# Moving the gab projection and its decay/beta chain into the retention phase, with a later retention score step and an explicit activation-table preload

A Trainium2 kernel in raw Bass, reviewed for correctness before it was run.

## The reference

~~~python
import jax, jax.numpy as jnp
from jax import lax
import numpy as np
import jax
import jax.numpy as jnp
D_MODEL = 2048
BATCH = 1
SEQ = 256
DEPTH = 1
N_META = 16
SB_HEADS = 8
SB_HEAD_DIM = D_MODEL // 16
SB_WIDTH = SB_HEADS * SB_HEAD_DIM
POOL_WINDOWS = (2, 4, 8, 16)
POOL_GROUPS = len(POOL_WINDOWS)
POOL_WIDTH = D_MODEL // 2
POOL_GROUP_DIM = POOL_WIDTH // POOL_GROUPS
Q_BLOCK = 128
RMS_EPS = 1e-6
IN_SIZES = (SB_WIDTH, SB_WIDTH, SB_WIDTH, SB_WIDTH, POOL_WIDTH, POOL_WIDTH, D_MODEL, D_MODEL)
IN_COLS = sum(IN_SIZES)
def rmsnorm(x, gain):
    xf = x.astype(jnp.float32)
    y = xf * lax.rsqrt(jnp.mean(xf * xf, axis=-1, keepdims=True) + RMS_EPS)
    return (y * gain.astype(jnp.float32)).astype(x.dtype)
def stick_breaking_block(q_blk, k_pre, v_pre, q0):
    nq = q_blk.shape[1]
    nk = k_pre.shape[1]
    z = jnp.einsum('bqhd,bkhd->bhqk', q_blk.astype(jnp.float32), k_pre.astype(jnp.float32)) * (SB_HEAD_DIM ** -0.5)
    qpos = q0 + jnp.arange(nq)
    kpos = jnp.arange(nk)
    causal = kpos[None, :] < qpos[:, None]
    log_1m_beta = jnp.where(causal, jax.nn.log_sigmoid(-z), 0.0)
    between = lax.cumsum(log_1m_beta, axis=3, reverse=True) - log_1m_beta
    a = jnp.where(causal, jnp.exp(jax.nn.log_sigmoid(z) + between), 0.0)
    o = jnp.einsum('bhqk,bkhd->bqhd', a, v_pre.astype(jnp.float32))
    return o
def stick_breaking_attention(q, k, v):
    L = q.shape[1]
    bounds = [(0, N_META)] + [(s, min(s + Q_BLOCK, L)) for s in range(N_META, L, Q_BLOCK)]
    outs = [stick_breaking_block(q[:, s:e], k[:, :e], v[:, :e], s) for (s, e) in bounds]
    return jnp.concatenate(outs, axis=1)
def multiscale_pool(u):
    L = u.shape[1]
    wmax = max(POOL_WINDOWS)
    c = jnp.cumsum(jnp.pad(u, ((0, 0), (wmax, 0), (0, 0))), axis=1)
    steps = jnp.arange(1, L + 1, dtype=jnp.float32)[None, :, None]
    outs = []
    for g, w in enumerate(POOL_WINDOWS):
        sl = slice(g * POOL_GROUP_DIM, (g + 1) * POOL_GROUP_DIM)
        win_sum = c[:, wmax:, sl] - c[:, wmax - w:wmax - w + L, sl]
        cnt = jnp.minimum(steps, float(w))
        outs.append(win_sum / cnt - u[:, :, sl])
    return jnp.stack(outs, axis=2)
def hybrid_layer(x, gain, w_in, pool_w, pool_scale, w_attn_up, w_pool_up, w_out):
    B, L, _ = x.shape
    h = rmsnorm(x, gain)
    zin = h @ w_in.astype(h.dtype)
    cuts = np.cumsum(IN_SIZES)[:-1].tolist()
    q, k, v, g_attn, u, g_pool, m_attn, m_pool = jnp.split(zin, cuts, axis=-1)
    q = q.reshape(B, L, SB_HEADS, SB_HEAD_DIM)
    k = k.reshape(B, L, SB_HEADS, SB_HEAD_DIM)
    v = v.reshape(B, L, SB_HEADS, SB_HEAD_DIM)
    o_attn = stick_breaking_attention(q, k, v).reshape(B, L, SB_WIDTH)
    o_attn = (o_attn * jax.nn.silu(g_attn.astype(jnp.float32))).astype(x.dtype)
    y_attn = o_attn @ w_attn_up.astype(x.dtype)
    pooled = multiscale_pool(u.astype(jnp.float32))
    mixed = jnp.einsum('blgc,gcd->blgd', pooled, pool_w.astype(jnp.float32)).reshape(B, L, POOL_WIDTH)
    o_pool = (mixed * pool_scale.astype(jnp.float32) * jax.nn.silu(g_pool.astype(jnp.float32))).astype(x.dtype)
    y_pool = o_pool @ w_pool_up.astype(x.dtype)
    merged = jax.nn.sigmoid(m_attn) * y_attn + jax.nn.sigmoid(m_pool) * y_pool
    return x + merged @ w_out.astype(x.dtype)
def first_inputs(seed: int = 0) -> dict:
    key = jax.random.key(seed)
    ks = jax.random.split(key, 10)
    f32 = jnp.float32
    x = jax.random.normal(ks[0], (BATCH, SEQ, D_MODEL), f32)
    meta_tokens = jax.random.normal(ks[1], (N_META, D_MODEL), f32)
    norm_gain = 1.0 + 0.02 * jax.random.normal(ks[2], (DEPTH, D_MODEL), f32)
    w_in = jax.random.normal(ks[3], (DEPTH, D_MODEL, IN_COLS), f32) * D_MODEL ** -0.5
    pool_w = jax.random.normal(ks[4], (DEPTH, POOL_GROUPS, POOL_GROUP_DIM, POOL_GROUP_DIM), f32) * POOL_GROUP_DIM ** -0.5
    pool_scale = 1.0 + 0.1 * jax.random.normal(ks[5], (DEPTH, POOL_WIDTH), f32)
    w_attn_up = jax.random.normal(ks[6], (DEPTH, SB_WIDTH, D_MODEL), f32) * SB_WIDTH ** -0.5
    w_pool_up = jax.random.normal(ks[7], (DEPTH, POOL_WIDTH, D_MODEL), f32) * POOL_WIDTH ** -0.5
    w_out = jax.random.normal(ks[8], (DEPTH, D_MODEL, D_MODEL), f32) * D_MODEL ** -0.5
    final_gain = 1.0 + 0.02 * jax.random.normal(ks[9], (D_MODEL,), f32)
    return {"x": x, "meta_tokens": meta_tokens, "norm_gain": norm_gain, "w_in": w_in,
            "pool_w": pool_w, "pool_scale": pool_scale, "w_attn_up": w_attn_up,
            "w_pool_up": w_pool_up, "w_out": w_out, "final_gain": final_gain}
def first_block(x, meta_tokens, norm_gain, w_in, pool_w, pool_scale, w_attn_up, w_pool_up, w_out, final_gain):
    B = x.shape[0]
    meta = jnp.broadcast_to(meta_tokens.astype(x.dtype)[None], (B, N_META, x.shape[2]))
    hs = jnp.concatenate([meta, x], axis=1)
    for layer in range(DEPTH):
        hs = hybrid_layer(hs, norm_gain[layer], w_in[layer], pool_w[layer], pool_scale[layer],
                          w_attn_up[layer], w_pool_up[layer], w_out[layer])
    return rmsnorm(hs, final_gain)[:, N_META:]
CHUNK = 64
RET_HEADS = 8
RET_DK = D_MODEL // 16
RET_DV = D_MODEL // RET_HEADS
GDN_HEADS = 16
GDN_DK = D_MODEL // GDN_HEADS
GDN_DV = D_MODEL // GDN_HEADS
CONV_K = 4
XATTN_HEADS = 4
XATTN_DH = D_MODEL // XATTN_HEADS
MEM_TOKENS = 256
D_FF = 4 * D_MODEL
ROPE_THETA = 10000.0
NORM_EPS = 1e-6
GDN_QKV = 2 * GDN_HEADS * GDN_DK + GDN_HEADS * GDN_DV
IN_SPLITS = (RET_HEADS * RET_DK, RET_HEADS * RET_DK, RET_HEADS * RET_DV, RET_HEADS * RET_DV,
             GDN_QKV, GDN_HEADS, GDN_HEADS, GDN_HEADS * GDN_DV, D_MODEL, D_MODEL)
IN_WIDTH = sum(IN_SPLITS)
def rms_norm(x, g):
    xf = x.astype(jnp.float32)
    y = xf * lax.rsqrt(jnp.mean(xf * xf, axis=-1, keepdims=True) + NORM_EPS)
    return (y * g.astype(jnp.float32)).astype(x.dtype)
def l2_normalize(t):
    return t * lax.rsqrt(jnp.sum(t * t, axis=-1, keepdims=True) + 1e-6)
def rope(t, positions):
    d = t.shape[-1]
    inv_freq = 1.0 / (ROPE_THETA ** (jnp.arange(0, d, 2, dtype=jnp.float32) / d))
    ang = positions.astype(jnp.float32)[..., None] * inv_freq
    cos = jnp.cos(ang)[:, :, None, :]
    sin = jnp.sin(ang)[:, :, None, :]
    t1, t2 = t[..., : d // 2], t[..., d // 2:]
    return jnp.concatenate([t1 * cos - t2 * sin, t1 * sin + t2 * cos], axis=-1)
def to_chunks(t):
    b, s, h, d = t.shape
    return t.reshape(b, s // CHUNK, CHUNK, h, d).transpose(1, 0, 3, 2, 4)
def from_chunks(t):
    n, b, h, c, d = t.shape
    return t.transpose(1, 0, 3, 2, 4).reshape(b, n * c, h, d)
def causal_conv(t, w):
    c = t.shape[-1]
    return lax.conv_general_dilated(
        t, w.astype(t.dtype)[:, None, :], window_strides=(1,),
        padding=[(CONV_K - 1, 0)], dimension_numbers=("NWC", "WIO", "NWC"),
        feature_group_count=c)
def retention_chunked(q, k, v):
    b, _, h, dk = q.shape
    dv = v.shape[-1]
    idx = jnp.arange(CHUNK, dtype=jnp.float32)
    log_gamma = jnp.log1p(-jnp.exp2(-5.0 - jnp.arange(RET_HEADS, dtype=jnp.float32)))
    intra_decay = jnp.exp(log_gamma[:, None, None] * jnp.abs(idx[:, None] - idx[None, :]))
    q_decay = jnp.exp(log_gamma[:, None] * (idx + 1.0))[:, :, None]
    k_decay = jnp.exp(log_gamma[:, None] * (CHUNK - 1.0 - idx))[:, :, None]
    chunk_decay = jnp.exp(log_gamma * CHUNK)[:, None, None]
    def step(state, xs):
        q_i, k_i, v_i = xs
        scores = jnp.einsum("bhid,bhjd->bhij", q_i, k_i) * intra_decay
        o = (jnp.einsum("bhij,bhje->bhie", scores, v_i)
             + jnp.einsum("bhid,bhde->bhie", q_i * q_decay, state))
        state = state * chunk_decay + jnp.einsum("bhjd,bhje->bhde", k_i * k_decay, v_i)
        return state, o
    s0 = jnp.zeros((b, h, dk, dv), jnp.float32)
    _, o = lax.scan(step, s0, (to_chunks(q), to_chunks(k), to_chunks(v)))
    return from_chunks(o)
def gated_delta_chunked(q, k, v, g, beta):
    b, _, h, dk = q.shape
    dv = v.shape[-1]
    qc, kc, vc = to_chunks(q), to_chunks(k), to_chunks(v)
    gc = to_chunks(g[..., None])[..., 0]
    bc = to_chunks(beta[..., None])
    cum_g = jnp.cumsum(gc, axis=-1)
    causal = jnp.tril(jnp.ones((CHUNK, CHUNK), dtype=bool))
    strict = jnp.tril(jnp.ones((CHUNK, CHUNK), dtype=bool), -1)
    decay = jnp.exp(jnp.where(causal, cum_g[..., :, None] - cum_g[..., None, :], -jnp.inf))
    kb = kc * bc
    eye = jnp.eye(CHUNK, dtype=jnp.float32)
    m = jnp.where(strict, jnp.einsum("nbhid,nbhjd->nbhij", kb, kc) * decay, 0.0)
    t = lax.linalg.triangular_solve(eye + m, jnp.broadcast_to(eye, m.shape),
                                    left_side=True, lower=True, unit_diagonal=True)
    u = t @ (vc * bc)
    w = t @ (kb * jnp.exp(cum_g)[..., None])
    qk = jnp.einsum("nbhid,nbhjd->nbhij", qc, kc) * decay
    def step(state, xs):
        q_i, k_i, u_i, w_i, g_i, qk_i = xs
        v_new = u_i - w_i @ state
        o = (q_i * jnp.exp(g_i)[..., None]) @ state + qk_i @ v_new
        g_last = g_i[..., -1:]
        state = (state * jnp.exp(g_last)[..., None]
                 + jnp.einsum("bhcd,bhce->bhde", k_i * jnp.exp(g_last - g_i)[..., None], v_new))
        return state, o
    s0 = jnp.zeros((b, h, dk, dv), jnp.float32)
    _, o = lax.scan(step, s0, (qc, kc, u, w, cum_g, qk))
    return from_chunks(o)
def hybrid_mixer(h, positions, w_in, conv_w, a_log, dt_bias, ret_gn_g, gdn_norm_g, w_out):
    f32 = jnp.float32
    b, s, _ = h.shape
    proj = h @ w_in
    (rq, rk, rv, rg, gqkv, ga, gb, gz, gate_a, gate_b) = jnp.split(
        proj, np.cumsum(IN_SPLITS)[:-1].tolist(), axis=-1)
    rq = rope(rq.astype(f32).reshape(b, s, RET_HEADS, RET_DK), positions)
    rk = rope(rk.astype(f32).reshape(b, s, RET_HEADS, RET_DK), positions) * (RET_DK ** -0.5)
    rv = rv.astype(f32).reshape(b, s, RET_HEADS, RET_DV)
    yr = retention_chunked(rq, rk, rv)
    mu = jnp.mean(yr, axis=-1, keepdims=True)
    var = jnp.mean(jnp.square(yr - mu), axis=-1, keepdims=True)
    yr = (yr - mu) * lax.rsqrt(var + 1e-5) * ret_gn_g.astype(f32).reshape(RET_HEADS, RET_DV)
    yr = jax.nn.silu(rg.astype(f32)) * yr.reshape(b, s, RET_HEADS * RET_DV)
    gqkv = jax.nn.silu(causal_conv(gqkv, conv_w)).astype(f32)
    gq, gk, gv = jnp.split(gqkv, [GDN_HEADS * GDN_DK, 2 * GDN_HEADS * GDN_DK], axis=-1)
    gq = l2_normalize(gq.reshape(b, s, GDN_HEADS, GDN_DK)) * (GDN_DK ** -0.5)
    gk = l2_normalize(gk.reshape(b, s, GDN_HEADS, GDN_DK))
    gv = gv.reshape(b, s, GDN_HEADS, GDN_DV)
    beta = jax.nn.sigmoid(gb.astype(f32))
    log_a = -jnp.exp(a_log.astype(f32)) * jax.nn.softplus(ga.astype(f32) + dt_bias.astype(f32))
    yg = gated_delta_chunked(gq, gk, gv, log_a, beta)
    yg = yg * lax.rsqrt(jnp.mean(yg * yg, axis=-1, keepdims=True) + NORM_EPS) * gdn_norm_g.astype(f32)
    yg = jax.nn.silu(gz.astype(f32)) * yg.reshape(b, s, GDN_HEADS * GDN_DV)
    merged = jax.nn.sigmoid(gate_a.astype(f32)) * yr + jax.nn.sigmoid(gate_b.astype(f32)) * yg
    return merged.astype(h.dtype) @ w_out
def cross_attention(h, mem_n, w_q, w_kv, w_o):
    f32 = jnp.float32
    b, s, _ = h.shape
    q = (h @ w_q).reshape(b, s, XATTN_HEADS, XATTN_DH).astype(f32)
    k, v = jnp.split(mem_n @ w_kv, 2, axis=-1)
    k = k.reshape(b, -1, XATTN_HEADS, XATTN_DH).astype(f32)
    v = v.reshape(b, -1, XATTN_HEADS, XATTN_DH).astype(f32)
    scores = jnp.einsum("bshd,bmhd->bhsm", q, k) * (XATTN_DH ** -0.5)
    p = jax.nn.softmax(scores, axis=-1)
    o = jnp.einsum("bhsm,bmhd->bshd", p, v).reshape(b, s, D_MODEL).astype(h.dtype)
    return o @ w_o
def second_inputs(seed: int = 0) -> dict:
    key = jax.random.key(seed)
    ks = jax.random.split(key, 24)
    f32 = jnp.float32
    def dense(k, shape, fan_in):
        return jax.random.normal(k, shape, f32) * (fan_in ** -0.5)
    def gain(k, shape):
        return 1.0 + 0.02 * jax.random.normal(k, shape, f32)
    dt = jnp.exp(jax.random.uniform(ks[5], (DEPTH, GDN_HEADS), f32)
                 * (jnp.log(0.1) - jnp.log(0.001)) + jnp.log(0.001))
    return {
        "x": jax.random.normal(ks[0], (BATCH, SEQ, D_MODEL), f32),
        "mem": jax.random.normal(ks[1], (BATCH, MEM_TOKENS, D_MODEL), f32),
        "positions": jnp.broadcast_to(jnp.arange(SEQ, dtype=jnp.int32), (BATCH, SEQ)),
        "norm_mix_g": gain(ks[2], (DEPTH, D_MODEL)),
        "w_in": dense(ks[3], (DEPTH, D_MODEL, IN_WIDTH), D_MODEL),
        "conv_w": dense(ks[4], (DEPTH, CONV_K, GDN_QKV), CONV_K),
        "gdn_a_log": jnp.log(jax.random.uniform(ks[6], (DEPTH, GDN_HEADS), f32, 1.0, 16.0)),
        "gdn_dt_bias": dt + jnp.log(-jnp.expm1(-dt)),
        "ret_gn_g": gain(ks[7], (DEPTH, RET_HEADS * RET_DV)),
        "gdn_norm_g": gain(ks[8], (DEPTH, GDN_DV)),
        "w_out": dense(ks[9], (DEPTH, D_MODEL, D_MODEL), D_MODEL),
        "norm_x_g": gain(ks[10], (DEPTH, D_MODEL)),
        "norm_mem_g": gain(ks[11], (DEPTH, D_MODEL)),
        "w_xq": dense(ks[12], (DEPTH, D_MODEL, D_MODEL), D_MODEL),
        "w_xkv": dense(ks[13], (DEPTH, D_MODEL, 2 * D_MODEL), D_MODEL),
        "w_xo": dense(ks[14], (DEPTH, D_MODEL, D_MODEL), D_MODEL),
        "norm_ffn_g": gain(ks[15], (DEPTH, D_MODEL)),
        "w_ff1": dense(ks[16], (DEPTH, D_MODEL, D_FF), D_MODEL),
        "w_ff2": dense(ks[17], (DEPTH, D_FF, D_MODEL), D_FF),
        "norm_final_g": gain(ks[18], (D_MODEL,)),
    }
def second_block(x, mem, positions, norm_mix_g, w_in, conv_w, gdn_a_log, gdn_dt_bias,
              ret_gn_g, gdn_norm_g, w_out, norm_x_g, norm_mem_g, w_xq, w_xkv, w_xo,
              norm_ffn_g, w_ff1, w_ff2, norm_final_g):
    for l in range(DEPTH):
        h = rms_norm(x, norm_mix_g[l])
        x = x + hybrid_mixer(h, positions, w_in[l], conv_w[l], gdn_a_log[l], gdn_dt_bias[l],
                             ret_gn_g[l], gdn_norm_g[l], w_out[l])
        h = rms_norm(x, norm_x_g[l])
        mem_n = rms_norm(mem, norm_mem_g[l])
        x = x + cross_attention(h, mem_n, w_xq[l], w_xkv[l], w_xo[l])
        h = rms_norm(x, norm_ffn_g[l])
        x = x + jnp.square(jax.nn.relu(h @ w_ff1[l])) @ w_ff2[l]
    return rms_norm(x, norm_final_g)
def setup_inputs(seed=0):
    out = dict(first_inputs(seed))
    for name, value in second_inputs(seed + 1).items():
        if name != "x":
            out[name + "_2"] = value
    return out
def reference(
    x, meta_tokens, norm_gain, w_in, pool_w, pool_scale, w_attn_up, w_pool_up, w_out,
    final_gain, mem_2, positions_2, norm_mix_g_2, w_in_2, conv_w_2, gdn_a_log_2, gdn_dt_bias_2,
    ret_gn_g_2, gdn_norm_g_2, w_out_2, norm_x_g_2, norm_mem_g_2, w_xq_2, w_xkv_2, w_xo_2,
    norm_ffn_g_2, w_ff1_2, w_ff2_2, norm_final_g_2,
):
    x = first_block(
        x, meta_tokens, norm_gain, w_in, pool_w, pool_scale, w_attn_up, w_pool_up, w_out,
        final_gain,
    )
    return second_block(
        x, mem_2, positions_2, norm_mix_g_2, w_in_2, conv_w_2, gdn_a_log_2, gdn_dt_bias_2,
        ret_gn_g_2, gdn_norm_g_2, w_out_2, norm_x_g_2, norm_mem_g_2, w_xq_2, w_xkv_2, w_xo_2,
        norm_ffn_g_2, w_ff1_2, w_ff2_2, norm_final_g_2,
    )
_drawn_inputs = setup_inputs
def setup_inputs(seed=0):
    import zlib
    import numpy as np
    out = dict(_drawn_inputs(seed))
    spreads = {}
    factors = {'norm_gain': 4.155,
     'norm_mix_g_2': 3.348,
     'ret_gn_g_2': 8.0,
     'gdn_norm_g_2': 8.0,
     'norm_x_g_2': 8.0,
     'norm_mem_g_2': 8.0,
     'norm_ffn_g_2': 13.912,
     'norm_final_g_2': 7.729}
    for name, (base, spread) in spreads.items():
        noise = np.random.default_rng([zlib.crc32(name.encode()), seed]).standard_normal(out[name].shape)
        drawn = base * np.exp(spread * noise) if base else spread * noise
        out[name] = jnp.asarray(drawn.astype(out[name].dtype))
    for name, factor in factors.items():
        out[name] = (out[name] * factor).astype(out[name].dtype)
    return out
~~~

## The kernel before

This version passed the check below.

Parts that the change does not touch are left out, as marked.

~~~python
import numpy as np
import concourse.bass as bass
from concourse import mybir
ALU = mybir.AluOpType
ACT = mybir.ActivationFunctionType
F32 = mybir.dt.float32
F32R = mybir.dt.float32r
I32 = mybir.dt.int32
P = P_ = 128
D = 2048
NT = 16
T = 256
META = 16
L = T + META
UNIT = 2048
PI = float(np.pi)
def pairs():
    out = []
    def add(tag, i, src, c0, nu=2, r0=0, kt=8, nc=256):
        out.append((tag, i, src, r0, c0, nu, kt, nc))
    for j in range(4):
        add("u", j, "w_in", 4096 + 256 * j)
    for j in range(4):
        add("gp", j, "w_in", 5120 + 256 * j)
    for n, tag in enumerate("qkv"):
        for j in range(4):
            add(tag, j, "w_in", 1024 * n + 256 * j)
    for j in range(8):
        add("mp", j, "w_in", 8192 + 256 * j)
        add("pu", j, "w_pool_up", 256 * j, nu=1)
    for j in range(4):
        add("ga", j, "w_in", 3072 + 256 * j)
    for j in range(8):
        add("ma", j, "w_in", 6144 + 256 * j)
        add("au", j, "w_attn_up", 256 * j, nu=1)
    for j in range(8):
        add("wo", j, "w_out", 256 * j)
    for h in range(4):
        add("rq", h, "w_in_2", 256 * h)
        add("rk", h, "w_in_2", 1024 + 256 * h)
        add("rv", h, "w_in_2", 2048 + 512 * h, nu=4, kt=4, nc=512)
        add("rg", h, "w_in_2", 4096 + 512 * h, nu=4, kt=4, nc=512)
        add("gta", h, "w_in_2", 14368 + 512 * h, nu=4, kt=4, nc=512)
    add("gab", 0, "w_in_2", 12288, nu=1, kt=16, nc=32)
    for h in range(8):
        add("dq", h, "w_in_2", 6144 + 256 * h)
        add("dk", h, "w_in_2", 8192 + 256 * h)
        add("dv", h, "w_in_2", 10240 + 256 * h)
        if h % 2 == 0:
            add("gz", h // 2, "w_in_2", 12320 + 512 * (h // 2), nu=4, kt=4, nc=512)
        else:
            add("gtb", h // 2, "w_in_2", 16416 + 512 * (h // 2), nu=4, kt=4, nc=512)
    for j in range(8):
        add("mk", j, "w_xkv_2", 256 * j)
    for j in range(4):
        add("mv", j, "w_xkv_2", 2048 + 512 * j, nu=4, kt=4, nc=512)
    for j in range(8):
        add("wo2", j, "w_out_2", 256 * j)
    for j in range(8):
        add("xq", j, "w_xq_2", 256 * j)
    for j in range(8):
        add("xo", j, "w_xo_2", 256 * j)
    for b in range(8):
        for j in range(4):
            add("f1", (b, j), "w_ff1_2", 1024 * b + 256 * j)
        for j in range(4):
            add("f2", (b, j), "w_ff2_2", 512 * j, nu=2, r0=1024 * b, kt=4, nc=512)
    return out
def unit_order(order):
    out, pi = [], 0
    while pi < len(order):
        if order[pi][0:2] in TURNS:
            out += [(pi + k % 2, k // 2) for k in range(4)]
            pi += 2
        else:
            out += [(pi, k) for k in range(order[pi][5])]
            pi += 1
    return out
TURNS = {("u", 0), ("rq", 0), ("mk", 0), ("wo2", 0), ("xq", 0), ("xo", 0), ("f1", (0, 0))}
VEC = {}
for _name, _n in (("norm_gain", 16), ("final_gain", 16), ("norm_mix_g_2", 16), ("norm_x_g_2", 16),
                  ("norm_mem_g_2", 16), ("norm_ffn_g_2", 16), ("norm_final_g_2", 16), ("pool_scale", 8),
                  ("ret_gn_g_2", 16), ("gdn_norm_g_2", 1), ("conv_w_2", 192), ("dt", 16), ("alog", 16)):
    VEC[_name] = (sum(n for _, n in VEC.values()), _n)
NVEC = sum(n for _, n in VEC.values())
CON = {}
for _name, _n in (("ident", 128), ("ones", 128), ("nones", 128), ("ntri", 128), ("upto", 128), ("beyond", 128),
                  ("strict", 128), ("room", 128), ("eye", 64), ("m1", 64), ("m2", 64), ("m4", 64), ("m8", 64),
                  ("m16", 64), ("m32", 64), ("invf", 1), ("eps6", 1), ("eps5", 1), ("eps12", 1), ("sgn", 1), ("mhalf", 4)):
    CON[_name] = (sum(n for _, n in CON.values()), _n)
NCON = sum(n for _, n in CON.values())
# ... lines 92 to 122 left out
class Ring:
    def __init__(self, places):
        self.places, self.turn, self.freed, self.held = list(places), 0, {}, set()
    def take(self):
        while True:
            self.turn += 1
            p = self.places[self.turn % len(self.places)]
            if p not in self.held:
                return p, self.freed.get(p)
    def free(self, p, name, value):
        self.held.discard(p)
        self.freed[p] = (name, value)
class Plan:
# ... lines 136 to 140 left out
    def add(self, stage, key, **values):
        self.steps.append((stage, key))
        self.at[stage, key] = values
        return values
RAW, SPL = 3, 3
COLS = [(0, 256, 0), (256, 400, 112), (400, 416, 240)]
def make_plan():
    P = Plan()
# ... lines 149 to 166 left out
    def lo_to(n):
        while done["lo"] < min(n, 2 * len(units)):
# ... lines 169 to 172 left out
            if k == 1:
                load_to(j + 1 + RAW)
    tasks = []
    def slot():
        for g in list(tasks):
            if next(g, "end") == "end":
                tasks.remove(g)
    def drain():
        while tasks:
            slot()
    waiting = []
    def begin(kind, tag, ready):
        t, idx, src, r0, c0, nu, kt, nc = order[done["pair"]]
        assert t == tag, (t, tag)
        done["pair"] += 1
        bank, freed = main.take()
        P.pairs.append({"kind": kind, "tag": tag, "idx": idx, "nu": nu, "kt": kt, "nc": nc, "bank": bank, "freed": freed, "ready": ready})
        return P.pairs[-1]
    def unit(half=False, hooks={}, lazy=False, first=None, last=None):
        j = done["unit"]
        done["unit"] += 1
# ... lines 194 to 198 left out
        if (j, 1) in hooks:
            hooks[j, 1]()
        if half:
            slot()
        lo_to(2 * (j + SPL) - 1)
# ... lines 204 to 211 left out
    def read_late():
        while waiting:
            waiting.pop()()
    def pair(kind, tag, ready, evac, half=False, lazy=False, hooks={}, defer=False):
        p = begin(kind, tag, ready)
        full = done["unit"] + p["nu"]
        def read():
            name, value = evac(tag, p["idx"], p["bank"], full)
            main.free(p["bank"], name, value)
        for k in range(p["nu"]):
            end = k == p["nu"] - 1
            unit(half, hooks, lazy and end, read_late if k == 0 else None, (lambda: waiting.append(read)) if end and defer else read if end else None)
    def turns(kind, two, ready, half=False, hooks={}):
        ps = [(begin(kind, tag, ready), evac) for tag, evac in two]
        full = done["unit"] + 3
        def read(n):
            def f():
                p, evac = ps[n]
                name, value = evac(p["tag"], p["idx"], p["bank"], full + n)
                main.free(p["bank"], name, value)
            return f
        for k in range(4):
            unit(half, hooks, first=read_late if k == 0 else None, last=read(k - 2) if k > 1 else None)
    def evac(stage, idx, b, full, by="ev", **more):
        s = 0 if stage in ("u", "k", "v", "gab", "res", "rv", "rg", "gta", "gz", "gtb") else up("sum")
        return add(stage, idx, b=b, full=full, sum=s, ev=up(by), **more)
    def emptied(r):
        return ("sum", r["sum"]) if r["sum"] else ("ev", r["ev"])
    first, ready1 = [], [None] * NT
# ... lines 241 to 257 left out
    for pi in range(2):
        t, idx, src, _, c0, nu, kt, nc = order[pi]
        first.append(main.take()[0])
        P.pairs.append({"kind": "W", "tag": t, "idx": idx, "nu": nu, "kt": kt, "nc": nc, "bank": first[pi], "freed": None, "ready": phase1})
    done["pair"], done["hi"], done["lo"], done["unit"] = 2, 2, 4, 4
    for j in range(2):
# ... lines 264 to 299 left out
    def first_rows():
        evac("u", 0, first[0], 3, pool=up("pooled"))
    def second_read():
        name, value = emptied(evac("u", 1, first[1], 4, pool=up("pooled")))
        main.free(first[1], name, value)
    def load_rest():
        add("load_rest", 0)
    hooks = {(4, 0): first_rows, (4, 1): second_read, (6, 0): load_rest}
    def ev_u(tag, j, bs, full):
        r = evac("u", j, bs, full, pool=up("pooled"))
        return emptied(r)
    for j in range(2, 4):
        pair("W", "u", phase1, ev_u, hooks=hooks)
    def ev_gp(tag, j, bs, full):
        t, f = tmp.take()
        r = evac("gp", j, bs, full, t=t, tf=f, sig=up("sig"), g=up("gated"))
        tmp.free(t, "gated", r["g"])
        return emptied(r)
    for j in range(4):
        pair("T", "gp", phase1, ev_gp)
    def g_mix():
        for g in range(4):
# ... lines 322 to 326 left out
            yield
    tasks.append(g_mix())
    def ev_plain(stage):
        def f(tag, j, bs, full):
            return emptied(evac(stage, j, bs, full))
        return f
    def ev_v(tag, j, bs, full):
        r = evac("v", j, bs, full)
        tasks.append(g_v(j))
        return emptied(r)
    def g_v(j):
        yield
# ... lines 339 to 352 left out
    def g_att(h):
        b, bf = side.take()
        r = add("att_z", h, b=b, bf=bf, full=up("att_pe"), s=up("att_act", 3), sp=up("att_sp"), spc=up("att_pool", 3))
        side.held.add(b)
        yield
        yield
# ... lines 359 to 365 left out
    def g_heads():
# ... lines 367 to 369 left out
        while h < 8 or live:
            if h < 8 and slots % 2 == 0:
                live.append(g_att(h))
                h += 1
            slots += 1
# ... lines 375 to 377 left out
            yield
    tasks.append(g_heads())
    gate = {}
    def ev_gate(stage):
        def f(tag, j, bs, full):
            t, tf = tmp.take()
            gate[0] = t
            return emptied(evac(stage, j, bs, full, t=t, tf=tf, sig=up("sig")))
        return f
    def ev_pu(tag, j, bs, full):
        r = evac("pu", j, bs, full, t=gate[0])
        tmp.free(gate[0], "ev", r["ev"])
        return emptied(r)
    phase_b1 = ("b_lo", [at["mix", k // 2]["lo"] for k in range(8)])
    for j in range(8):
# ... lines 393 to 396 left out
    def ev_ga(tag, j, bs, full):
        t, tf = tmp.take()
        t2, tf2 = tmp.take()
        r = evac("ga", j, bs, full, t=t, tf=tf, t2=t2, tf2=tf2, sig=up("sig"), x=up("ga_x", 2), hi=up("b_hi"), lo=up("b_lo"))
        tmp.free(t2, "ga_x", r["x"] - 1)
        tmp.free(t, "b_lo", r["lo"])
        return emptied(r)
    for j in range(4):
        pair("T", "ga", phase1, ev_ga)
    def ev_au(tag, j, bs, full):
        t2, tf2 = tmp.take()
        r = evac("au", j, bs, full, t=gate[0], t2=t2, tf2=tf2, m=up("merged"))
        tmp.free(gate[0], "ev", r["ev"])
        tmp.free(t2, "merged", r["m"])
        return emptied(r)
    phase_b2 = ("b_lo", [at["ga", k // 2]["lo"] for k in range(8)])
    for j in range(8):
# ... lines 414 to 437 left out
    def ev_res(stage, names):
        def f(tag, idx, bs, full):
            j = idx[1] if isinstance(idx, tuple) else idx
            r = evac("res", (stage, idx), bs, full, j=j, before=P.xlast.get(j))
            P.xlast[j] = r["ev"]
            if names:
                late.append(j)
                if 1 < len(late) and j < 7:
                    nrm_add(names, late.pop(0))
            return emptied(r)
        return f
    def fold(name):
# ... lines 450 to 462 left out
    def early(stage, res, last, keys):
# ... lines 464 to 466 left out
        return {(last, 0): f}
    def hooks_for(j, stage, res, keys, nu=2):
        return early(stage, res, done["unit"] + nu - 1, keys) if j else {}
    for j in range(8):
        if j == 2:
            tasks.append(g_trig())
        pair("T", "wo", phase2, ev_res("wo", ("n1", "n2")), lazy=j == 7, hooks=hooks_for(j == 7, "a3", "wo", range(8)))
        if 3 <= j < 7:
# ... lines 475 to 484 left out
    def second_half(stage, res, keys, then=None):
# ... lines 486 to 493 left out
        return {(used, 1): f(0), (used + 1, 0): f(1)}
    phase3 = ("a_lo", Ready("a3", 1))
    hooks3 = second_half("a3", {"res": "wo"}, range(8, NT), lambda: flush(("n1", "n2")))
    def g_factors():
# ... lines 498 to 519 left out
    P.xn = {}
    tasks.append(g_factors())
    def g_gab(t):
        yield
        b, bf = side.take()
        r = add("gab1", 0, b=b, bf=bf, t=t, full=up("gab_pe"), v=up("gab_vec", 3), a=up("gab_act", 5))
        tmp.free(t, "gab_pe", r["full"])
        side.free(b, "gab_act", r["a"] - 4)
        for _ in range(4):
            yield
        b, bf = side.take()
        r = add("gab2", 0, b=b, bf=bf, full=up("gab_pe"), a=up("gab_act", 2), v=up("gab_vec"))
        side.free(b, "gab_act", r["a"])
        yield
    def ev_token_gate(stage, then):
        def f(tag, h, bs, full):
            a, b = tmp.take(), tmp.take()
            ts = (a[0], b[0])
            tmp.held.update(ts)
            r = evac(stage, h, bs, full, t=ts, tf=(a[1], b[1]))
            tasks.append(g_gate(stage, h, r, then))
            return emptied(r)
        return f
    def g_gate(stage, h, r, then):
        ts = r["t"]
        add(stage + "_sig", h, t=ts, tf=r["tf"], ev=r["ev"], sig=up("sig", 2))
        yield
        r = add(stage + "_in", h, t=ts, g=up("gated", 2))
        tmp.free(ts[0], "gated", r["g"] - 1)
        tmp.free(ts[1], "gated", r["g"])
        if then:
            tasks.append(then(h))
        yield
    def ev_rqk(n):
        def f(tag, h, bs, full):
            r = evac(tag, h, bs, full)
            t, tf = tmp.take()
            tmp.held.add(t)
            add("rshift", (h, n), t=t, tf=tf, s=32 * (h + 1))
            return emptied(r)
        return f
    def ev_rv(tag, h, bs, full):
        tasks.append(g_ret(h))
        return emptied(evac("rv", h, bs, full))
    def g_ret(h):
        for n in range(2):
            m = at["rshift", (h, n)]
            r = add("rope", (h, n), t=m["t"], s=m["s"], v=up("ret_vec", 3))
            tmp.free(m["t"], "ret_vec", r["v"])
        yield
        while NT // 2 - 1 not in P.xn:
            yield
        for e in range(2):
            b, bf = side.take()
            r = add("rsc", (h, e), b=b, bf=bf, full=up("ret_pe"), v=up("ret_vec"))
            side.free(b, "ret_vec", r["v"])
        yield
        b0, f0 = side.take()
        b1, f1 = side.take()
        r = add("rav", h, b=(b0, b1), bf=(f0, f1), full=up("ret_pe"), v=up("ret_vec", 8), a=up("ret_act", 2))
        side.held.update((b0, b1))
        yield
        r = add("rn", h, b=(b0, b1), v=up("ret_vec", 4))
        side.free(b0, "ret_vec", r["v"] - 2)
        side.free(b1, "ret_vec", r["v"])
        normed.add(h)
        yield
    normed = set()
    def g_rtr(h):
        while h not in normed:
            yield
        add("rgt", h, v=up("ret_vec", 4))
        yield
        if h == 3:
            yield
        for e in range(2):
            b, bf = side.take()
            r = add("rtr", (h, e), b=b, bf=bf, full=up("ret_pe"), m=up("ret_m", 2))
            side.free(b, "ret_m", r["m"])
            yield
    for h in range(4):
        if h == 0:
            turns("T", (("rq", ev_rqk(0)), ("rk", ev_rqk(1))), phase3, half=True, hooks=hooks3)
        else:
            pair("T", "rq", phase3, ev_rqk(0))
            pair("T", "rk", phase3, ev_rqk(1))
        pair("N", "rv", phase3, ev_rv)
        pair("N", "rg", phase3, ev_token_gate("rg", None))
        pair("N", "gta", phase3, ev_token_gate("gta", g_rtr))
    def ev_gab(tag, j, bs, full):
        t, tf = tmp.take()
        r = evac("gab", j, bs, full, t=t, tf=tf)
        tmp.held.add(t)
        tasks.append(g_gab(t))
        return emptied(r)
    pair("G", "gab", phase3, ev_gab, half=True)
    P.cacc, P.used = None, {}
    def ev_conv(n):
        def f(tag, h, bs, full):
            if h == 0 and n == 0:
                add("begin_gdn", 0)
            r = evac("conv", (h, n), bs, full)
            tasks.append(g_conv(n, h))
            return emptied(r)
        return f
    def g_conv(n, h):
        r = add("cv0", (h, n), v=up("cnv_vec", 4), cf=P.cacc)
        yield
        r = add("cv1", (h, n), v=up("cnv_vec", 4))
        t, tf = tmp.take()
        tmp.held.add(t)
        r = add("cvs", (h, n), t=t, tf=tf, a=up("cnv_act"))
        yield
        if n == 2:
            r = add("cvv", h, t=t, z=up("cnv_vec"))
            tmp.free(t, "cnv_vec", r["z"])
            P.cacc = ("cnv_vec", r["z"])
            P.at["got", ("v", h)] = ("cnv_vec", r["z"])
            tasks.append(g_gdn(h))
            return
        r = add("cvq", (h, n), t=t, z=up("cnv_vec"), a=up("cnv_act", 2))
        yield
        r = add("cvl", (h, n), t=t, lo=up("cnv_vec"))
        yield
        b, bf = side.take()
        r = add("cvn", (h, n), t=t, b=b, bf=bf, full=up("cnv_pe"), a=up("cnv_act", 2))
        side.free(b, "cnv_act", r["a"] - 1)
        P.cacc = ("cnv_pe", r["full"])
        yield
        r = add("cvy", (h, n), t=t, y=up("cnv_vec"))
        tmp.free(t, "cnv_vec", r["y"])
        P.at["got", ("qk"[n], h)] = ("cnv_vec", r["y"])
    gates, ended = set(), set()
    def gate_done(h):
        gates.add(h)
        return iter(())
    ev_gz_all, ev_gtb_all = ev_token_gate("gz", None), ev_token_gate("gtb", gate_done)
    def ev_gz(tag, h, bs, full):
        assert not h or 2 * h - 1 in ended
        return ev_gz_all(tag, h, bs, full)
    def g_gdn(h):
# ... lines 661 to 664 left out
        side.free(b1, "gdn_act", r["e"])
        side.held.add(b2)
        yield
        b3, f3 = side.take()
# ... lines 669 to 743 left out
    for h in range(8):
        pair("T", "dq", phase3, ev_conv(0), half=True)
        pair("T", "dk", phase3, ev_conv(1), half=True)
        pair("T", "dv", phase3, ev_conv(2), half=True)
        if h % 2 == 0:
            pair("N", "gz", phase3, ev_gz, half=True)
            continue
        if h == 7:
            td, f = tmp.take()
            tmp.held.add(td)
            add("diag", 0, t=td, tf=f, v=up("nrm_vec", 2))
            u = done["unit"]
# ... lines 756 to 762 left out
            first_mem = {(u + 2, 0): loads, (u + 3, 0): lambda: memn(range(4), u + 3)}
        pair("N", "gtb", phase3, ev_gtb_all, half=True, lazy=h == 7, hooks=first_mem if h == 7 else {})
    for n in range(2, 8):
        add("load_mb", n)
# ... lines 767 to 770 left out
    def ev_act(stage):
        def f(tag, j, bs, full):
            return "eva", add(stage, j, b=bs, full=full, ev=up("eva", 4))["ev"]
        return f
    turns("T", (("mk", ev_plain("mk")), ("mk", ev_plain("mk"))), phase4, half=True, hooks=hooks4)
    for j in range(2, 8):
        pair("T", "mk", phase4, ev_plain("mk"), half=True)
    for j in range(4):
        pair("N", "mv", phase4, ev_act("mv"), hooks=hooks_for(j == 3, "a4", None, range(6), 4))
# ... lines 780 to 787 left out
    def g_finish(name):
# ... lines 789 to 793 left out
        yield
    tasks.append(g_finish("n3"))
    def ev_xq(tag, j, bs, full):
        r = evac("xq", j, bs, full)
        if j % 2:
            tasks.append(g_x(j // 2))
        return emptied(r)
    def g_x(h):
        yield
# ... lines 803 to 819 left out
        yield
    turns("T", (("xq", ev_xq), ("xq", ev_xq)), phase6, half=True, hooks=hooks6)
    for j in range(2, 8):
        pair("T", "xq", phase6, ev_xq, half=True, hooks=hooks_for(j == 7, "a6", None, range(4)))
    P.xq_end = done["unit"]
    for j in range(4, 6):
        add("a6", j, used=P.xq_end, hi=up("a_hi"), lo=up("a_lo"))
    phase7 = ("a_lo", Ready("a6", 2))
    ev_xo = ev_res("xo", ("n4",))
    turns("T", (("xo", ev_xo), ("xo", ev_xo)), phase7, half=True)
    for j in range(2, 8):
        pair("T", "xo", phase7, ev_xo, half=True, lazy=j == 7, hooks=hooks_for(j == 7, "a7", "xo", range(8)))
    P.xo_end = done["unit"]
    hooks8 = second_half("a7", {"res": "xo"}, range(8, NT), lambda: flush(("n4",)))
    phase8 = ("a_lo", Ready("a7", 1))
    tasks.append(g_finish("n4"))
    P.b_end = None
    add("load_fg", 0)
    def g_xt():
        yield
        yield
        for i in range(8):
# ... lines 842 to 844 left out
            yield
    tasks.append(g_xt())
    def ev_f2(tag, i, bs, full):
        r = add("f2", i, b=bs, full=full, ev=up("fadd", 2))
# ... lines 849 to 855 left out
    def ev_f1(tag, i, bs, full):
        t, tf = tmp.take()
        r = evac("f1", i, bs, full, t=t, tf=tf, a=up("f_act"), hi=up("b_hi"), lo=up("b_lo"), b_end=P.b_end)
        tmp.free(t, "b_lo", r["lo"])
        return emptied(r)
    def all_weights():
        hi_to(len(units))
        lo_to(2 * len(units))
    for b in range(8):
        if b == 0:
            turns("T", (("f1", ev_f1), ("f1", ev_f1)), phase8, half=True, hooks=hooks8)
        for j in range(2 if b == 0 else 0, 4):
            pair("T", "f1", phase8, ev_f1)
# ... lines 869 to 909 left out
    for j in (1, 2):
        last_out("vec", j, 1)
        last_store("vec", j, 1, 1)
    assert done["unit"] == len(units) and done["pair"] == len(order) and not tasks
    return P
def program(nc, A):
    P = make_plan()
    at, units = P.at, P.units
    sems = {}
    def S(name):
        if name not in sems:
            sems[name] = nc.alloc_semaphore("s_" + name)
# ... lines 922 to 944 left out
    AA = ar.get([P_, 2, NT * L], F32R, "AA")
    Ahi, Alo = AA[:, 0, :], AA[:, 1, :]
    X = ar.get([P_, NT, T], F32, "X")
# ... lines 948 to 951 left out
    for i in range(4):
        o = ar.off
        tmps.append(ar.get([P_, 512], F32, f"tmp{i}"))
        tmps_r.append(place(o, [P_, 512], F32R))
    boff = ar.off
    BB = ar.get([P_, 2, 8 * T], F32R, "BB")
# ... lines 958 to 1001 left out
    ST = ar.get([P_, 2, 384], name="ST")
# ... lines 1003 to 1022 left out
    def block(where, name, shape=(P_, 4, 128)):
        where.append(ar.off)
        return ar.get(list(shape), name=name)
    cst = block(kpos, "cst", (P_, 2, T + 3))
# ... lines 1027 to 1032 left out
    U = block(vpos, "U")
# ... lines 1034 to 1040 left out
    HALF = [slice(0, 64), slice(64, 128)]
    EARLY, LATE = HALF
    ob = ar.get([P_, 2, T], name="ob")
    gz.append(ar.get([P_, 512], name="gz_1"))
    osum = ar.get([P_, 4], name="osum")
    ors = ar.get([P_, 4], name="ors")
# ... lines 1047 to 1065 left out
    XT = place(kpos[0], [P_, 2, D], name="XT")
# ... lines 1067 to 1072 left out
    double = [nc.alloc_psum_tensor(f"double{i}", [P_, 1024], F32) for i in range(2)]
    bank = {i: nc.alloc_psum_tensor(f"bank{i}", [P_, 512], F32) for i in range(2, 6)}
# ... lines 1075 to 1110 left out
    SC = float(512 ** -0.5)
    HS = [k // 2 for k in range(8)] + [4] * 4 + [5] * 4
    HS_AT = [(0, 2), (2, 4), (4, 6), (6, 8), (8, 12), (12, 16)]
    TOKEN = {"mem": (fmem, "nm"), "tok": (ftok, "n2")}
    ROW = {"n1": rs1, "n3": rs, "n4": rs}
    RET_END = P.n["ret_m"]
    gdn_end = at["g_tr", 7]["m"]
    def tensor_program(q):
# ... lines 1119 to 1122 left out
        def ones_sum(r, src, n):
            q.matmul(bank[r["b"]][:, 0:n], C("ones"), src, start=True, stop=True, skip_group_check=True).then_inc(S("nrm_pe"), 1)
        def mm_group(out, lhsT, rhs, start=True, stop=True):
            return q.matmul(out, lhsT, rhs, start=start, stop=stop, skip_group_check=True)
        def transpose(out, in_, ident=None):
# ... lines 1128 to 1138 left out
        def mm(key):
# ... lines 1140 to 1142 left out
            kind, out = pr["kind"], double[pr["bank"]]
            if k == 0 and half == 0:
                free(pr["freed"])
            if j < 2:
                q.wait_ge(S("first_lo"), 2 * j + half + 1)
            else:
                q.wait_ge(S("w_lo"), 2 * j + half + 1)
            split = j in P.split
            if split:
                q.wait_ge(S("w_lo"), 2 * j + 2)
            s = j % SPL
            wh = whi[s][:, 0:kt * nc_].rearrange("p (t c) -> p t c", t=kt)
            wl = wlo[s][:, 0:kt * nc_].rearrange("p (t c) -> p t c", t=kt)
            for i in range(kt) if split else range(half * kt // 2, (half + 1) * kt // 2):
                a = k * kt + i
                name, ready = pr["ready"]
                if j < 2 and i % 4 == 2:
                    q.wait_ge(S("w_lo"), 2 * j + half + 1)
                if asked.get(name, 0) < ready[a]:
                    asked[name] = ready[a]
                    q.wait_ge(S(name), ready[a])
                both = operand(pr, a)
                hh, hl = both[:, 0, :], both[:, 1, :]
                first, last = k == 0 and i == 0, k == pr["nu"] - 1 and i == kt - 1
                for m in (half,) if split else range(1 if kind == "G" else 2):
                    cs = slice(m * 128, (m + 1) * 128)
                    if kind == "W":
# ... lines 1170 to 1182 left out
            if split and k:
                ins.then_inc(S("last"), 1)
            elif half == 1:
                ins.then_inc(S("w_used"), 1)
        def s_r0s(_, r):
# ... lines 1188 to 1246 left out
        def s_gab1(_, r):
            free(r["bf"])
            q.wait_ge(S("ev"), at["gab", 0]["ev"])
            for k in range(2):
                ins = transpose(bank[r["b"]][:, 32 * k:32 * (k + 1)], tmps[r["t"]][0:32, k * 128:(k + 1) * 128], C("ident")[0:32, 0:32])
# ... lines 1252 to 1265 left out
        def s_rav(h, r):
# ... lines 1267 to 1270 left out
            V_ = rv[h % 2]
            for e in range(2):
                b, cs = bank[r["b"][e]], slice(e * 256, (e + 1) * 256)
                mm_group(b[:, 0:256], ST[:, e, 0:128], V_[:, 0, cs])
                mm_group(b[:, 256:512], ST[:, e, 128:256], V_[:, 0, cs], start=True, stop=False)
                ins = mm_group(b[:, 256:512], ST[:, e, 256:384], V_[:, 1, cs], start=False, stop=True)
            ins.then_inc(S("ret_pe"), 1)
        def s_rtr(key, r):
# ... lines 1279 to 1285 left out
        def s_cvn(key, r):
            free(r["bf"])
            q.wait_ge(S("ones_r"), 1)
            q.wait_ge(S("cnv_act"), at["cvq", key]["a"])
            mm_group(bank[r["b"]][:, :], ones_r[:, :], cacc_r[:, :], start=True, stop=False)
            q.wait_ge(S("cnv_vec"), at["cvl", key]["lo"])
            mm_group(bank[r["b"]][:, :], ones_r[:, :], tmps_r[r["t"]][:, :], start=False, stop=True).then_inc(S("cnv_pe"), 1)
        def got(what, h):
            name, value = at["got", (what, h)]
# ... lines 1295 to 1380 left out
        def s_g_o(key, r):
# ... lines 1382 to 1388 left out
            for g in range(2):
                o = b[:, g * 128:(g + 1) * 128]
                if t_:
                    mm_group(o, cross[s][:, 2 + g, :], U[:, g, :], start=True, stop=False)
                ins = mm_group(o, qkt[s][:, 2 * g + t_, :], U[:, 2 * t_ + g, :], start=not t_, stop=True)
            ins.then_inc(S("gdn_pe"), 1)
        def s_g_tr(h, r):
# ... lines 1396 to 1452 left out
    def scalar_program(q):
# ... lines 1454 to 1548 left out
            else:
                dst = acc[name]
                if name in ("n1", "n2", "nm"):
                    q.wait_ge(S("a_lo"), P.layer1)
                elif name == "n3":
                    q.wait_ge(S("gdn_m"), gdn_end)
                else:
                    q.wait_ge(S("nrm_vec"), at["fin", "n3"]["r"])
            if name == "n2":
                for m in range(2):
                    q.activation(dst[:, m * T:(m + 1) * T], src[:, m * T:(m + 1) * T], ACT.Square,
                                 scale=V("final_gain", 2 * k + m)).then_inc(S("nrm_act"), 1)
            else:
                q.activation(dst[:, :], src, ACT.Square).then_inc(S("nrm_act"), 1)
        def s_fin(name, r):
            q.wait_ge(S("nrm_pe"), r["full"])
            if r["by"] == "row":
                if name == "n4":
                    q.wait_ge(S("ev"), at["xq", 7]["ev"])
                rsqrt(ROW[name][:, :], bank[r["b"]][:, 0:T], 1.0 / D, C("eps6"), "nrm_act", r["a"])
            else:
                eps = C("eps6") if name == "mem" else C("eps12")
                rsqrt(TOKEN[name][0][:, :], bank[r["b"]][:, 0:2], 1.0 / D, eps, "nrm_act", r["a"])
        def s_mixf(_, r):
            q.wait_ge(S("nrm_pe"), r["full"])
            rsqrt(rs2, bank[r["b"]][:, 0:T], 1.0 / D, C("eps12"), "nrm_act", r["a"])
        def gained(stage, scale):
            def f(k, r):
                if stage == "a3":
                    q.wait_ge(S("nrm_vec"), at["begin2", 0]["g12"])
                q.wait_ge(S("w_used"), r["used"])
                q.wait_ge(S("ev"), at["res", (r["res"], k // 2)]["ev"])
                q.activation(Ahi[:, k * T:(k + 1) * T], X[:, k, :], ACT.Copy, scale=scale(k)).then_inc(S("a_hi"), 1)
            return f
        def s_trig(n, r):
            if n:
                q.wait_ge(S("trig_vec"), r["v"])
                if n == 1:
                    q.activation(sinb[:, :], ang[:, :], ACT.Sin, scale=C("sgn")).then_inc(S("trig_act"), 1)
                else:
                    q.activation(cosb[:, :], ang[:, :], ACT.Sin).then_inc(S("trig_act"), 1)
        def s_gab1(_, r):
            b = bank[r["b"]][:, 0:64].rearrange("p (t c) -> p t c", t=2)
            q.wait_ge(S("gab_vec"), r["v"] - 2)
            q.activation(beta[:, :, :], b[:, :, 16:32], ACT.Sigmoid).then_inc(S("gab_act"), 1)
            q.activation(gtm2[:, :, :], gtm[:, :, :], ACT.Abs).then_inc(S("gab_act"), 1)
            q.wait_ge(S("gab_act"), r["a"] - 3)
            q.activation(gtm2[:, :, :], gtm2[:, :, :], ACT.Exp, scale=-1.0).then_inc(S("gab_act"), 1)
            q.wait_ge(S("gab_act"), r["a"] - 2)
            q.activation(gtm2[:, :, :], gtm2[:, :, :], ACT.Ln, bias=1.0).then_inc(S("gab_act"), 1)
            q.activation(ea[:, :], V("alog", 0, 16), ACT.Exp).then_inc(S("gab_act"), 1)
        def s_gab2(_, r):
            q.wait_ge(S("gab_pe"), r["full"])
            b = bank[r["b"]]
            q.activation(cum[:, :, :], b[:, 0:32].rearrange("p (t c) -> p t c", t=2), ACT.Copy).then_inc(S("gab_act"), 1)
            q.activation(rest[:, :], b[:, 32:48], ACT.Copy).then_inc(S("gab_act"), 1)
        def token_sigmoid(gate):
            def f(h, r):
                for m in range(2):
                    t = tmps[r["t"][m]][:, :]
                    if gate:
                        free(r["tf"][m])
                    q.wait_ge(S("ev"), r["ev"])
                    q.activation(t, gate(h, m) if gate else t, ACT.Sigmoid).then_inc(S("sig"), 1)
            return f
        def s_rtr(key, r):
            h, e = key
            q.wait_ge(S("ret_pe"), r["full"])
            for d in range(2):
                k = 4 * h + 2 * e + d
                q.activation(Macc2[:, k, :], bank[r["b"]][:, d * T:(d + 1) * T], ACT.Copy, scale=V("ret_gn_g_2", k)).then_inc(S("ret_m"), 1)
        def s_rav(h, r):
            q.wait_ge(S("ret_vec"), r["v"])
            rsqrt(rsd[:, :], mv[:, :, 1], 1.0, C("eps5"), "ret_act", r["a"])
        def s_begin_gdn(_, r):
            q.wait_ge(S("ret_m"), RET_END)
            q.activation(ones_r[:, :], C("ones"), ACT.Copy).then_inc(S("ones_r"), 1)
        def s_cvs(key, r):
            free(r["tf"])
            q.wait_ge(S("cnv_vec"), at["cv1", key]["v"])
            q.activation(tmps[r["t"]][:, :], f2(cacc), ACT.Sigmoid).then_inc(S("cnv_act"), 1)
        def s_cvq(key, r):
            q.wait_ge(S("cnv_vec"), r["z"])
            s = tmps[r["t"]][:, :]
            q.activation(s, f2(qkv[key[1]]), ACT.Square).then_inc(S("cnv_act"), 1)
            q.wait_ge(S("cnv_act"), r["a"] - 1)
            q.activation(cacc_r[:, :], s, ACT.Copy).then_inc(S("cnv_act"), 1)
        def s_cvn(key, r):
            q.preload_act_table_set("natural_log_exp_and_others")
            q.wait_ge(S("cnv_pe"), r["full"])
            rsqrt(tmps[r["t"]][:, :], bank[r["b"]][:, :], 1.0, C("eps6"), "cnv_act", r["a"])
        def s_g_dec(h, r):
            if not h:
                q.wait_ge(S("gab_act"), at["gab2", 0]["a"])
            q.preload_act_table_set("natural_log_exp_and_others")
            q.wait_ge(S("gdn_vec"), r["a2"])
            q.activation(f2(dE), f2(dM), ACT.Exp).then_inc(S("gdn_act"), 1)
# ... lines 1646 to 1720 left out
        def s_tables(_, r):
            q.preload_act_table_set("natural_log_exp_and_others")
        def s_fsq(j, r):
            for m in range(2):
# ... lines 1725 to 1758 left out
    def vector_program(q):
# ... lines 1760 to 1986 left out
        def s_trig(n, r):
# ... lines 1988 to 1990 left out
            MAGIC = 12582912.0
            PI_IN = 3.1415925
# ... lines 1993 to 2522 left out
def kernel(**inputs):
# ... lines 2524 to 2527 left out
    A = {k: nc.dram_tensor(f"in_{k}", a.shape, mybir.dt.from_np(a.dtype), kind="ExternalInput").ap() for k, a in arrays.items()}
    A["out"] = nc.dram_tensor("out_0", (P, 2, D), F32, kind="ExternalOutput").ap()
# ... lines 2530 to 2534 left out
~~~

## The change

The small `gab` projection and the chain that turns it into beta and the log decays used to sit between retention and the delta-rule phase. The change puts its weight unit before retention head 2, so that the transposes, softplus and cumulative sums run beneath the large retention matmuls and are ready long before the first GDN head. `g_ret` gets one more slot between rope and the score matmuls. `s_gab1` loads the table set that holds both exp and ln once, ahead of Abs, Exp and Ln.

~~~diff
--- before.py
+++ after.py
@@ -35,14 +35,15 @@
         add("au", j, "w_attn_up", 256 * j, nu=1)
     for j in range(8):
         add("wo", j, "w_out", 256 * j)
     for h in range(4):
+        if h == 2:
+            add("gab", 0, "w_in_2", 12288, nu=1, kt=16, nc=32)
         add("rq", h, "w_in_2", 256 * h)
         add("rk", h, "w_in_2", 1024 + 256 * h)
         add("rv", h, "w_in_2", 2048 + 512 * h, nu=4, kt=4, nc=512)
         add("rg", h, "w_in_2", 4096 + 512 * h, nu=4, kt=4, nc=512)
         add("gta", h, "w_in_2", 14368 + 512 * h, nu=4, kt=4, nc=512)
-    add("gab", 0, "w_in_2", 12288, nu=1, kt=16, nc=32)
     for h in range(8):
         add("dq", h, "w_in_2", 6144 + 256 * h)
         add("dk", h, "w_in_2", 8192 + 256 * h)
         add("dv", h, "w_in_2", 10240 + 256 * h)
@@ -566,8 +567,9 @@
             m = at["rshift", (h, n)]
             r = add("rope", (h, n), t=m["t"], s=m["s"], v=up("ret_vec", 3))
             tmp.free(m["t"], "ret_vec", r["v"])
         yield
+        yield
         while NT // 2 - 1 not in P.xn:
             yield
         for e in range(2):
             b, bf = side.take()
@@ -596,24 +598,25 @@
             b, bf = side.take()
             r = add("rtr", (h, e), b=b, bf=bf, full=up("ret_pe"), m=up("ret_m", 2))
             side.free(b, "ret_m", r["m"])
             yield
+    def ev_gab(tag, j, bs, full):
+        t, tf = tmp.take()
+        r = evac("gab", j, bs, full, t=t, tf=tf)
+        tmp.held.add(t)
+        tasks.append(g_gab(t))
+        return emptied(r)
     for h in range(4):
+        if h == 2:
+            pair("G", "gab", phase3, ev_gab, half=True)
         if h == 0:
             turns("T", (("rq", ev_rqk(0)), ("rk", ev_rqk(1))), phase3, half=True, hooks=hooks3)
         else:
             pair("T", "rq", phase3, ev_rqk(0))
             pair("T", "rk", phase3, ev_rqk(1))
         pair("N", "rv", phase3, ev_rv)
         pair("N", "rg", phase3, ev_token_gate("rg", None))
         pair("N", "gta", phase3, ev_token_gate("gta", g_rtr))
-    def ev_gab(tag, j, bs, full):
-        t, tf = tmp.take()
-        r = evac("gab", j, bs, full, t=t, tf=tf)
-        tmp.held.add(t)
-        tasks.append(g_gab(t))
-        return emptied(r)
-    pair("G", "gab", phase3, ev_gab, half=True)
     P.cacc, P.used = None, {}
     def ev_conv(n):
         def f(tag, h, bs, full):
             if h == 0 and n == 0:
@@ -1590,8 +1593,9 @@
         def s_gab1(_, r):
             b = bank[r["b"]][:, 0:64].rearrange("p (t c) -> p t c", t=2)
             q.wait_ge(S("gab_vec"), r["v"] - 2)
             q.activation(beta[:, :, :], b[:, :, 16:32], ACT.Sigmoid).then_inc(S("gab_act"), 1)
+            q.preload_act_table_set("natural_log_exp_and_others")
             q.activation(gtm2[:, :, :], gtm[:, :, :], ACT.Abs).then_inc(S("gab_act"), 1)
             q.wait_ge(S("gab_act"), r["a"] - 3)
             q.activation(gtm2[:, :, :], gtm2[:, :, :], ACT.Exp, scale=-1.0).then_inc(S("gab_act"), 1)
             q.wait_ge(S("gab_act"), r["a"] - 2)
~~~

## The check

The check is the build for the chip, then a run in the instruction-level simulator with its race detector on. The run must end, and the outputs must be finite and agree with the reference within bounds. The ways it can end:

A. it passes
B. a data race: two accesses to the same memory (SBUF, PSUM or DRAM) that nothing orders, a PSUM bank conflict among them
C. a semaphore race: a wait that different increments can meet, or an increment or clear that is not ordered with a wait and can change what the wait sees
D. deadlock or hang: instructions wait on each other for ever, whether the build finds the cycle, the simulator stops, or the run times out
E. NaN or inf turns up in an output or on the way
F. wrong values: finite, but they differ from the reference by more than the check allows
G. a read of memory that was never written or still holds another tile's data, or an access out of bounds
H. the build refuses the kernel: no space, an operand or instruction that the hardware rules do not allow, or a check of the builder such as low-precision accumulation
I. the chip stops the program with an error

## The review, before the run

**Order of steps at the retention/GDN boundary (least trusted).** Each engine appears to walk `P.steps` in plan order, so a wait for increments that the same engine issues in a later step never ends. `s_begin_gdn` on ScalarE does `q.wait_ge(S("ret_m"), RET_END)`, with `RET_END = P.n["ret_m"]`. That is the total: 4 heads × 2 `rtr` steps × 2 increments = 16. The visible producer of `ret_m` is ScalarE's own `s_rtr`. Every `rtr` step must therefore precede `begin_gdn` in the plan.

`begin_gdn` is added inside `ev_conv(0)` for h = 0, when the `dq` pair is read. The last `rtr` comes from a chain of tasks started by the `gta` read of head 3. Slots needed after that read:
1. `gta_sig`
2. `gta_in`, which appends `g_rtr(3)`; `slot` iterates over a copy, so it starts in the next slot
3. `rgt`
4. the extra `if h == 3: yield`
5. `rtr (3, 0)`
6. `rtr (3, 1)`

Slots available: a unit with `half=True` has a slot in the middle and, by the apparent structure of `unit`, one at its end.
- Before, `gab` (one unit, half) gave 2 and `dq` (two units, half) gave 4. That is 6, exactly enough.
- After, `gab` is gone from this place and `dq` alone gives 4. When `dq` is read, `g_rtr(3)` has only reached its extra yield.

The count is the same whether a unit's end slot runs before or after its read. So `begin_gdn` now precedes both `rtr` steps of head 3. ScalarE reaches the wait with `ret_m` at 12, and the four missing increments sit behind it in its own queue. PE may still do the transposes, but nobody evacuates them. `ones_r` is never written, and the GDN convolution norm, which waits on `ones_r`, stalls as well. The one escape is hidden code in `unit` that gives more slots per unit. The exact fit of 6 in the old version argues against that.

**Temporary ring.** There are four places, and `take` skips held ones. At the `gab` read, head 1's `gta` pair is held at most, so at most three are held. `gab1` frees its tile before the `rq` read of head 2. Two takes cannot collide and `take` cannot spin.

**Side banks.** `gab1` and `gab2` take one bank each and free it with a counter. `rav` holds two of the banks 2 to 5 until `rn`. In `gab1`, ScalarE waits for `gab_vec` at `v - 2` before reading the bank, and the bank is freed at `a - 4`, after the beta read. Safe.

**gab_act counts.** beta is a−4, Abs a−3, Exp a−2, Ln a−1 and ea a. The two waits match. The preload adds no increment.

**Table preload.** The scalar skill page on activation tables says that one set carries exp and ln and that cheap functions such as abs are in every set. No numerical effect is expected.

**Extra yield in `g_ret`.** Rope still frees its tiles in the first slot. `rsc`, `rav` and `rn` finish within the eight `rg` and `gta` units, before the next head's `rq` is read. `normed` holds 3 in time. Safe.

**Weights.** `unit_order(order)` and `begin` both follow `pairs()`, and the `gab` entry moved in both places. The assert on the tag holds.

**Aliasing.** `gab2` used to come after `begin_gdn` and now runs inside retention. If `cum` or `rest` overlay retention buffers, that is a race. `beta` and `gtm` were already written before `begin_gdn`, so the small tiles are probably outside the overlay. Their allocation is not shown.

Chances: A 10, B 4, C 1, D 81, E 0.5, F 1.5, G 1, H 1, I 0.

Forecast: D

## The result

The version deadlocked.

~~~text
DeadlockException: Deadlock detected!
simulate(): machine quiescent with 47 timeline(s) still parked — deadlock:
  core 0 I-19116: parked on SemWait { wait: SyncWait { sync_type: semaphore, id: 125, ant_name: Some("s_ret_m"), wait_mode: sem_ge_imm, wait_value: Some(16), wait_reg: None }, receive_overhead_ns: 8 }
  core 0 I-19118: parked on DeviceAcquire { device: Engine { engine: Activation, component: WAIT_STAGE }, role: OTHER, parts: DeviceParts { mask: 65535, mode: 0 } }
  core 0 I-19119: parked on DeviceAcquire { device: Engine { engine: Activation, component: WAIT_STAGE }, role: OTHER, parts: DeviceParts { mask: 65535, mode: 0 } }
  core 0 I-19121: parked on DeviceAcquire { device: Engine { engine: Activation, component: WAIT_STAGE }, role: OTHER, parts: DeviceParts { mask: 65535, mode: 0 } }
  core 0 I-23747: parked on SemWait { wait: SyncWait { sync_type: semaphore, id: 125, ant_name: Some("s_ret_m"), wait_mode: sem_ge_imm, wait_value: Some(16), wait_reg: None }, receive_overhead_ns: 11 }
  core 0 I-27191: parked on SemWait { wait: SyncWait { sync_type: semaphore, id: 125, ant_name: Some("s_ret_m"), wait_mode: sem_ge_imm, wait_value: Some(16), wait_reg: None }, receive_overhead_ns: 35 }
  core 0 I-27192: parked on DeviceAcquire { device: Engine { engine: Pool, component: WAIT_STAGE }, role: OTHER, parts: DeviceParts { mask: 65535, mode: 0 } }
  core 0 I-27193: parked on DeviceAcquire { device: Engine { engine: Pool, component: WAIT_STAGE }, role: OTHER, parts: DeviceParts { mask: 65535, mode: 0 } }
  core 0 I-27195: parked on DeviceAcquire { device: Engine { engine: Pool, component: WAIT_STAGE }, role: OTHER, parts: DeviceParts { mask: 65535, mode: 0 } }
  core 0 I-27197: parked on DeviceAcquire { device: Engine { engine: Pool, component: WAIT_STAGE }, role: OTHER, parts: DeviceParts { mask: 65535, mode: 0 } }
  core 0 I-27199: parked on DeviceAcquire { device: Engine { engine: Pool, component: WAIT_STAGE }, role: OTHER, parts: DeviceParts { mask: 65535, mode: 0 } }
  core 0 I-27201: parked on DeviceAcquire { device: Engine { engine: Pool, component: WAIT_STAGE }, role: OTHER, parts: DeviceParts { mask: 65535, mode: 0 } }
  core 0 I-27203: parked on DeviceAcquire { device: Engine { engine: Pool, component: WAIT_STAGE }, role: OTHER, parts: DeviceParts { mask: 65535, mode: 0 } }
  core 0 I-27630: parked on SemWait { wait: SyncWait { sync_type: semaphore, id: 103, ant_name: Some("s_w_lo"), wait_mode: sem_ge_imm, wait_value: Some(362), wait_reg: None }, receive_overhead_ns: 0 }
[cut]
~~~

## Why

**The fault.** Moving the `gab` unit removed the slots in which retention head 3 finished ahead of `begin_gdn`. `s_begin_gdn` holds `q.wait_ge(S("ret_m"), RET_END)`, and `RET_END = P.n["ret_m"]` is the total over the plan. Each `rtr` step reserves `m=up("ret_m", 2)`, so 4 heads × 2 steps × 2 gives 16. The tool prints exactly `ant_name: Some("s_ret_m")` with `wait_value: Some(16)`.

**Order in the plan.** After the `gta` read of head 3, the tasks need six slots:
1. `gta_sig`
2. `gta_in`, which appends `g_rtr(3)`
3. `rgt`
4. the `if h == 3:` yield
5. `rtr (3, 0)`
6. `rtr (3, 1)`

`begin_gdn` is added when the first `dq` pair is read. With two slots per `half=True` unit, which is inferred because part of `unit` is left out, the old order gave `gab` 2 and `dq` 4. That is six, an exact fit. The new order gives four.

So by this count, and if each engine takes the steps in plan order (the dispatch is left out), in ScalarE's code the `begin_gdn` wait stands first and the `s_rtr` activations of head 3 stand after it. Those activations carry `.then_inc(S("ret_m"), 1)`. ScalarE waits for increments queued behind its own wait, and by this count `ret_m` stops at 12.

**The message.** I-19116 is parked on the wait for 16. I-19118, I-19119 and I-19121 are parked on the Activation wait stage. I-23747 and I-27191 wait for the same 16, and the instructions numbered just after I-27191 are parked on the Pool wait stage.

I-27630 wants `s_w_lo` at 362, which is 2 × 181, meaning both halves of units 0 to 180. Up to `wo` there are 112 units, four heads add 64 and `gab` adds 1. Hence `dq` of head 0 is units 177 and 178, and `dk` is 179 and 180. The wait is therefore for the second half of unit 180, the last of `dk`. For unit 178, the last of `dq`, the visible `lo_to(2 * (j + SPL) - 1)` reaches 361 halves, one short of 362, which fits a stop where `begin_gdn` enters the plan.

**Repair.** None is shown. One that keeps the early `gab` goes just before the `dq` loop (not run):

~~~python
while ("rtr", (3, 1)) not in P.at:
    slot()
~~~

This places all eight `rtr` steps before `begin_gdn`, so it cures the ordering, perhaps at the price of a PE gap. Dropping only the `if h == 3:` yield would still need five slots.

**Lines not involved.** The extra `yield` in `g_ret` does not enter the count: head 3 still reaches `normed` within the eight `rg` and `gta` units. The table preload and the place where `ev_gab` is defined do not touch this order.

**Not settled.** The value of `ret_m` is not printed, so whether four or two increments were missing is not shown. The `SemWait` lines name no engine: the neighbours of I-19116 and I-27191 suggest Activation and Pool, and I-23747 and I-27630 stay open. Whether the early `gab1` and `gab2` give the right values is also untested, because the run stopped here.

## On a chip

It would hang on a chip as well: the wait and the increments it needs stand in the wrong order on one engine. The Trainium skill's page "PSUM — Partial Sum Buffer" says that ScalarE's queue is strict FIFO, and its page "Debugging Trainium Hangs" lists unsatisfiable semaphore waits as a cause of hangs. The order of the steps rests on the code and the count above; no chip run is shown.

## The review in hindsight

The review was right in letter and cause. The deciding step was to treat `RET_END` as a total, find its ScalarE producer in `s_rtr`, and then count generator slots: "That is 6, exactly enough" before, against "`dq` alone gives 4" after. It then placed both `rtr` steps of head 3 behind `begin_gdn` in ScalarE's own queue, and the parked wait for 16 bears out that the total was not reached; whether both steps or one stood behind it is not shown.

The slot at the end of each unit was an inference, and the review marked it as one. It supported it by the exact fit of the version that passed. The two other printed timelines parked on the same value were not predicted, but the lines that issue those waits are left out, so this is no flaw.

## What to carry to other kernels

When a plan advances background tasks by a slot per unit of main work, moving a unit also moves those slots. For each step that waits for a total count, list the slots its last producer needs and count the slots that remain before the wait. If producer and waiter share an in-order queue, a shortage of one slot is a hang and not a delay, so tie the wait's place to the producer's step instead of to a count that happens to fit.
